# A change to a kernel

A Trainium2 kernel in Tile. Each change is traced through the code before it is run; then its result is given, and at the end why.

## The inputs

From the reference program:

~~~python
D_MODEL = 1024
BATCH = 1
SEQ = 1024
DEPTH = 1
RWKV_HEAD_DIM = 64
RWKV_DIM = D_MODEL // 2
RWKV_HEADS = RWKV_DIM // RWKV_HEAD_DIM
DECAY_LORA = 64
AAA_LORA = 64
GN_EPS = 64e-5
NSA_HEAD_DIM = 64
NSA_DIM = D_MODEL // 2
NSA_Q_HEADS = NSA_DIM // NSA_HEAD_DIM
NSA_KV_GROUPS = 2
NSA_GROUP_SIZE = NSA_Q_HEADS // NSA_KV_GROUPS
NSA_KV_DIM = NSA_KV_GROUPS * NSA_HEAD_DIM
CMP_BLOCK = 32
CMP_STRIDE = 16
CMP_HIDDEN = 256
SEL_BLOCK = 64
N_SELECT = 16
WINDOW = 512
Q_BLOCK = 128
ROPE_THETA = 500000.0
ROPE_DIM = NSA_HEAD_DIM // 4
MEM_LEN = 256
X_HEADS = 4
X_HEAD_DIM = D_MODEL // X_HEADS
D_FF = 2816
CONV_WIDTH = 3
LN_EPS = 1e-5
ALPHA = (2 * DEPTH) ** 0.25
BETA = (8 * DEPTH) ** -0.25
NEG = -1e30
BIG = 1e30
RWKV_COLS = 3 * RWKV_DIM + DECAY_LORA + AAA_LORA
NSA_COLS = NSA_DIM + 6 * NSA_KV_DIM + 3 * NSA_Q_HEADS
GATE_COLS = 2 * D_MODEL
N_IN = RWKV_COLS + NSA_COLS + GATE_COLS
kernel_name = 'hybrid_rwkv7_nsa_deepnorm_layer'
_first_inputs = setup_inputs
~~~

## The kernel

This version passes the check below. Parts that the changes do not touch are left out, as marked.

~~~python
import math
from contextlib import ExitStack
import numpy as np
import concourse.bass as bass
import concourse.tile as tile
from concourse import mybir
from concourse._compat import with_exitstack
F32 = mybir.dt.float32
F32R = mybir.dt.float32r
AF = mybir.ActivationFunctionType
OP = mybir.AluOpType
AX = mybir.AxisListType
PSUM = bass.MemoryType.PSUM
DRAM = bass.MemoryType.DRAM
P = 128
D = 1024
T = 1024
NT = T // P
HALF = 512
RC = 512
NSA0 = 3 * RC + 128
NSA_COLS = 512 + 6 * 128 + 24
GATE0 = NSA0 + NSA_COLS
FF = 2816
NF = FF // P
CH = 64
NC8 = HALF // CH
MEM = 256
ALPHA = 2.0 ** 0.25
LN_EPS = 1e-5
GN_EPS = 64e-5
DEC = math.exp(-0.5)
NEG = -1e30
X_SCALE = 256.0 ** -0.5
WUNIT = 1024
BRANCHES = (1, 2, 0)
AHEAD = 3
PB = 4
PSPLIT = "ggv"
FILL = (1, 0.9, 0.95, 0.95, 0.95, 0.95, 0.95, 0.95)
FILL0 = 0
PLAN = "mmmmmmmm" "aaaa" "a" "aaaammmm" "mmmmaaaa" "aaaa" "aa" "mmmmaama" "mmaa" "a" "maaammmm" + "aaaam" * 5
LAG = 3
GT = 8
XQ = 3
LC, LS = (2, 2)
GATES1 = (1, 1, 1, 1, 1, 1, 2, 4)
C_ONES = 0
C_GM = 128
C_M16 = 256
C_SCAN = 320
C_COS = C_SCAN + HALF
C_SIN = C_COS + P
C_CAU = C_SIN + P
C_TAIL = C_CAU + P
C_CMP = C_TAIL + P
C_CAUT = C_CMP + T
C_TAILT = C_CAUT + P
C_ANY = C_TAILT + P
C_HOT = C_ANY + 1
C_ID = C_HOT + 3
C_N = C_ID + P
# ... lines 63 to 81 left out
    half = 8
# ... lines 83 to 90 left out
def bc(ap, n):
    return ap[:, None, :].to_broadcast([ap.shape[0], n, ap.shape[1]])
class Act:
    def __init__(self, new, name, nk=8):
        self.h, self.l = [], []
        for a in range(2):
            self.h.append([new([P, 4, HALF], F32R, f"{name}h{a}{b}") for b in range(nk // 4)])
            self.l.append([new([P, 4, HALF], F32R, f"{name}l{a}{b}") for b in range(nk // 4)])
    def mov(self, k, half):
        return self.h[half][k // 4][:, k % 4, :], self.l[half][k // 4][:, k % 4, :]
    def sta(self, k, tt):
        half, q = divmod(tt, 4)
        s = slice(q * P, q * P + P)
        return self.h[half][k // 4][:, k % 4, s], self.l[half][k // 4][:, k % 4, s]
@with_exitstack
def layer_kernel(ctx: ExitStack, tc, I, out, cst):
    nc = tc.nc
    const = ctx.enter_context(tc.tile_pool(name="const", bufs=1))
    sm = ctx.enter_context(tc.tile_pool(name="sm", bufs=4))
    drp = ctx.enter_context(tc.tile_pool(name="drp", bufs=1, space=DRAM))
    cur = {}
    turn = {}
    def opened(name, side="left"):
        st = ExitStack()
        ctx.callback(st.close)
        return st, st.enter_context(tc.tile_pool(name=name, bufs=1, side=side, reuse_waits="tile"))
    def banks(name, **roles):
        if "psum" in cur:
            cur["psum"][0].close()
        st = ExitStack()
        ctx.callback(st.close)
        cur["psum"] = st, st.enter_context(tc.tile_pool(name=name, bufs=1, space=PSUM, reuse_waits="tile"))
        cur["banks"] = roles
    def stt(shape, dt=F32, name="st"):
        return cur["st"].tile(shape, dt, tag="st", name=name, bufs=cur["nst"])
    def b8(shape, dt=F32, name="b8"):
        if "plan" in cur:
            p, n = cur[next(cur["plan"])]
            return p.tile(shape, dt, tag="a8", name=name, bufs=n)
        return cur["b8"].tile(shape, dt, tag="a8", name=name, bufs=cur["n8"])
    def in_turn(key, xs):
        turn[key] = turn.get(key, -1) + 1
        return xs[turn[key] % len(xs)]
    def bank(role, name):
        b = in_turn(role, cur["banks"][role])
        return cur["psum"][1].tile([P, HALF], F32, tag=f"b{b}", name=name, bufs=1)
    def pg(name="pg"):
        return bank("g", name)
    def pss(name="pss"):
        return bank("s", name)
    def pst(name="pst"):
        return bank("t", name)
    def pso(name="pso"):
        return bank("o", name)
    V, S, G, PE, SP = nc.vector, nc.scalar, nc.gpsimd, nc.tensor, nc.sync
    ident = const.tile([P, P], F32, name="ident")
    SP.dma_start(ident, cst[:, C_ID:C_ID + P])
    _, wa = opened("wa", "right")
# ... lines 149 to 152 left out
    epsln = const.tile([P, 1], F32, name="epsln")
    V.memset(epsln, LN_EPS)
    epsgn = const.tile([P, 1], F32, name="epsgn")
    V.memset(epsgn, GN_EPS)
    def mm3(o, lh, ll, rh, rl, start, stop):
        PE.matmul(o, lh, rh, start=start, stop=False)
        PE.matmul(o, lh, rl, start=False, stop=False)
        PE.matmul(o, ll, rh, start=False, stop=stop)
    def split(src, h, l):
        S.activation(h, src, AF.Copy)
        V.tensor_sub(l, src, h.bitcast(F32))
    class W:
        def __init__(self, ku):
            self.ku, self.h, self.l = ku, [], []
        def at(self, k, c, m):
            u, q = divmod(k, self.ku)
            return self.h[u][:, q, c:c + m], self.l[u][:, q, c:c + m]
    def wload(pieces, kt=8):
        n = sum(p.shape[1] for p in pieces)
        w = W(min(kt, WUNIT // n))
        for k0 in range(0, kt, w.ku):
            ku = min(w.ku, kt - k0)
            wp = in_turn("w", cur["w"])
            raw = wp.tile([P, ku, n], F32, tag="raw", bufs=1, name="raw")
            h = wp.tile([P, ku, n], F32R, tag="wh", bufs=2, name="wh")
            l = wp.tile([P, ku, n], F32R, tag="wl", bufs=2, name="wl")
            o = 0
            for p in pieces:
                m = p.shape[1]
                SP.dma_start(raw[:, :, o:o + m], p[k0 * P:(k0 + ku) * P].rearrange("(k p) n -> p k n", p=P))
                o += m
            split(raw, h, l)
            w.h.append(h)
            w.l.append(l)
        return w
    def gemmT(o, w, cc, act, half, m=P, nk=8):
        for k in range(nk):
            mm3(o, *w.at(k, cc, m), *act.mov(k, half), k == 0, k == nk - 1)
    def gemmN(o, act, tt, w, cc, n, nk=8):
        for k in range(nk):
            mm3(o, *act.sta(k, tt), *w.at(k, cc, n), k == 0, k == nk - 1)
    def to_T(src, tt, act):
        half, q = divmod(tt, 4)
        for kh in range(2):
            pt = pst("toT").rearrange("p (k t) -> p k t", t=P)
            for k in range(4):
                PE.transpose(pt[:, k, :], src[:, (kh * 4 + k) * P:(kh * 4 + k + 1) * P], ident)
            sl = slice(q * P, q * P + P)
            split(pt, act.h[half][kh][:, :, sl], act.l[half][kh][:, :, sl])
    win = I["w_in"][0]
    x = I["x"][0]
    xT = Act(lambda sh, dt, n: xp.tile(sh, dt, name=n), "xT")
    xts = []
    def x_load(n):
        for _ in range(n):
            tt = len(xts)
            xt = p0.tile([P, D], F32, tag="xt", name="xt", bufs=6)
            SP.dma_start(xt, x[tt * P:(tt + 1) * P, :])
            xts.append(xt)
# ... lines 212 to 214 left out
    NV = 13 + 28 + 44 + 132 + 32
    pv = const.tile([P, NV], F32, name="pv")
# ... lines 217 to 222 left out
    for gi, grp in enumerate(groups):
        n = sum(r for _, r in grp)
        rows = p0.tile([P, P], F32, name=f"rows{gi}")
# ... lines 226 to 240 left out
    def pc(name, i):
        return pv[:, col[name] + i:col[name] + i + 1]
    ya = drp.tile([RC, T], F32, name="ya")
    yb = drp.tile([512, T], F32, name="yb")
    gscr = drp.tile([2048, T], F32, name="gscr")
    rawn = drp.tile([T, NSA_COLS], F32, name="rawn")
    cso = p0.tile([P, 2 * P], F32, name="cso")
    SP.dma_start(cso, cst[:, C_COS:C_CAU])
    def nsa_proj(cc, n, scale, nh, w=None, ahead=lambda tt: None):
        w = w or wload([win[:, NSA0 + cc:NSA0 + cc + n]])
        for tt in range(NT):
# ... lines 252 to 259 left out
            a = p0.tile([P, nh, 16], F32, name="rpa", tag="rpa", bufs=2)
            b = p0.tile([P, nh, 16], F32, name="rpb", tag="rpb", bufs=2)
# ... lines 262 to 266 left out
    rows_h = [slice(0, 64), slice(64, 128)]
    KHc = [const.tile([P, 64], F32R, name=f"KHc{g}") for g in range(2)]
    KLc = const.tile([67, 2, 64], F32R, name="KLc")
    VC = const.tile([P, 2, 130], F32R, name="VC")
# ... lines 271 to 274 left out
    def windows(cc, pe):
        blk = b8([P, 16, 2, 63], name="blk")
        for g in range(2):
            ev = p0.tile([P, 4, 2, 64], F32, name="ev", tag="ev", bufs=2)
# ... lines 279 to 291 left out
    def compress(bh, bl, w1, w2, is_k):
        ps = pg("cm")
# ... lines 294 to 299 left out
        w2s = sm.tile([P, 2, 64], F32, name="w2s", tag="w2s", bufs=1)
        SP.dma_start(w2s, I[w2][0].rearrange("(j p) d -> p j d", p=P))
        ps = pst("hT").rearrange("p (j i) -> p j i", i=256)
# ... lines 303 to 322 left out
    kscr = drp.tile([D, MEM], F32, name="kscr")
    vscr = drp.tile([MEM, D], F32, name="vscr")
    memh = p0.tile([P, 8, MEM], F32R, name="memh")
    meml = p0.tile([P, 8, MEM], F32R, name="meml")
    def mem_T():
        for mt in range(2):
            m = p0.tile([P, D], F32, tag="xt", name="mem", bufs=6)
            SP.dma_start(m, I["mem"][0][mt * P:(mt + 1) * P, :])
            for kh in range(2):
                pt = pst("mT").rearrange("p (k t) -> p k t", t=P)
                for k in range(4):
                    PE.transpose(pt[:, k, :], m[:, (kh * 4 + k) * P:(kh * 4 + k + 1) * P], ident)
                ms = slice(mt * P, mt * P + P)
                split(pt, memh[:, kh * 4:kh * 4 + 4, ms], meml[:, kh * 4:kh * 4 + 4, ms])
    def mem_k(j):
        w = wload([I["xa_wk"][0][:, j * 256:(j + 1) * 256]])
        for q in range(2):
            ps = pg("mk")
            for k in range(8):
                mm3(ps[:, :MEM], *w.at(k, q * P, P), memh[:, k], meml[:, k], k == 0, k == 7)
            t = stt([P, MEM], name="mks")
            S.activation(t, ps[:, :MEM], AF.Copy)
            SP.dma_start(kscr[j * 256 + q * P:j * 256 + q * P + P, :], t)
    def mem_v(j):
        w = wload([I["xa_wv"][0][:, j * 256:(j + 1) * 256]])
        for mt in range(2):
            ms = slice(mt * P, mt * P + P)
            ps = pg("mv")
            for k in range(8):
                mm3(ps[:, :256], memh[:, k, ms], meml[:, k, ms], *w.at(k, 0, 256), k == 0, k == 7)
            t = stt([P, 256], name="mvs")
            S.activation(t, ps[:, :256], AF.Copy)
            SP.dma_start(vscr[ms, j * 256:(j + 1) * 256], t)
# ... lines 356 to 360 left out
    om = const.tile([P, 17], F32, name="om")
# ... lines 362 to 365 left out
    hbias = const.tile([P, 8], F32, name="hbias")
# ... lines 367 to 386 left out
    def gate_parts():
        while gq:
            j = gq.pop(0)
            w = wload([win[:, GATE0 + j * P:GATE0 + (j + 1) * P]])
            for half in range(2):
# ... lines 392 to 396 left out
                t = cur["st"].tile([P, HALF], F32, tag="gst", name="gst", bufs=1)
# ... lines 398 to 400 left out
    gates = gate_parts()
    def gate_chunk(n=16):
        for _ in range(n):
            next(gates, None)
    scope0.close()
    r_scope, rp = opened("rp")
    cur.update(st=rp, w=[wa])
    banks("ps1", g=[0, 1], s=[2, 3, 6], b=[4], c=[5], o=[7])
    csr = rp.tile([P, C_COS], F32, name="csr")
    SP.dma_start(csr, cst[:, 0:C_COS])
    ones = csr[:, C_ONES:C_ONES + P]
    gmask = csr[:, C_GM:C_GM + P]
    lw = rp.tile([P, RC], F32, name="lw")
    SP.dma_start(lw[0:64, :], I["rwkv_w2"][0])
    SP.dma_start(lw[64:128, :], I["rwkv_a2"][0])
    def e2(name):
        return rp.tile([P, HALF], F32, tag="e", name=name, bufs=9)
    def ex(name):
        return rp.tile([P, HALF], F32, tag="ex", name=name, bufs=6)
    def et(name):
        return rp.tile([P, HALF], F32, tag="et", name=name, bufs=2)
    def ey(name):
        return rp.tile([P, HALF], F32, tag="ey", name=name, bufs=2)
    def ew(name):
        return rp.tile([P, HALF], F32, tag="ew", name=name, bufs=2)
    def ec(name):
        return rp.tile([P, HALF], F32, tag="ec", name=name, bufs=2)
    def k4(name, dt=F32):
        return rp.tile([P, NC8, 2, CH], dt, tag="k4", name=name, bufs=8)
    def k8(name):
        return rp.tile([P, NC8, 2, 2, CH], F32, tag="k8", name=name, bufs=2)
    def kd(name):
        return rp.tile([P, NC8, 2, CH], F32, tag="kd", name=name, bufs=2)
    LO = rp.tile([P, T], F32, name="LO")
    def shifted(ps, dst, idx, half, last):
        S.activation(dst, ps, AF.Identity, scale=om[:, idx:idx + 1])
        V.scalar_tensor_tensor(dst[:, 1:HALF], ps[:, 0:HALF - 1], pc("rwkv_mu", idx), dst[:, 1:HALF], op0=OP.mult, op1=OP.add)
        if half == 0:
            V.tensor_copy(last, ps[:, HALF - 1:HALF])
        else:
            V.scalar_tensor_tensor(dst[:, 0:1], last, pc("rwkv_mu", idx), dst[:, 0:1], op0=OP.mult, op1=OP.add)
    def project(w, cc, idx, dsts):
        last = sm.tile([P, 1], F32, name="last", tag="last", bufs=4)
        for half in range(2):
            ps = pg("prj")
            gemmT(ps, w, cc, xT, half)
            shifted(ps, dsts[half], idx, half, last)
    def inv_norm(sq, bank_, tile_, scale, eps):
        ps = bank_("vs")
        for b in range(4):
            PE.matmul(ps[:, 2 * b:2 * b + 2], sq[:, b * P:(b + 1) * P], ones[:, 0:P:64], start=True, stop=True)
        rs = sm.tile([P, 8], F32, name="rs", tag="rs", bufs=2)
        if eps is None:
            V.tensor_scalar(rs, ps[:, 0:8], scale, 1e-24, op0=OP.mult, op1=OP.max)
            S.activation(rs, rs, AF.Sqrt)
        else:
            S.activation(rs, ps[:, 0:8], AF.Sqrt, scale=scale, bias=eps)
        V.reciprocal(rs, rs)
        w = tile_("w")
        S.activation(w.rearrange("p (a d) -> p a d", d=64), rs[:, :, None].to_broadcast([P, 8, 64]), AF.Copy)
        ps = bank_("bc")
        for b in range(4):
            PE.transpose(ps[:, b * P:(b + 1) * P], w[:, b * P:(b + 1) * P], ident)
        return ps
    zvs = {}
    def rwkv_half(hp, half, X):
        Xr, Xk, Xv = X
        AG, CU, ET, E2, E3 = (e2(n) for n in ("AG", "CU", "ET", "E2", "E3"))
        lo = LO[:, half * HALF:(half + 1) * HALF]
        cs_ = slice(hp * P, hp * P + P)
        ps = pss("pw")
# ... lines 472 to 474 left out
        S.activation(E3, ps, AF.Tanh, scale=0.5, bias=hbias[:, hp:hp + 1])
        G.tensor_scalar(E3, E3, 0.5, 0.5, op0=OP.mult, op1=OP.add)
        S.activation(AG, ps2, AF.Tanh, scale=0.5, bias=hbias[:, 4 + hp:5 + hp])
        G.tensor_scalar(AG, AG, 0.5, 0.5, op0=OP.mult, op1=OP.add)
        r8 = lambda a: a.rearrange("p (c t) -> p c t", t=CH)
        V.tensor_tensor_scan(CU, csr[:, C_SCAN:C_SCAN + HALF], E3, 0.0, op0=OP.mult, op1=OP.add)
        S.activation(ET, CU, AF.Exp, scale=-DEC)
        S.activation(E2, CU, AF.Exp, scale=DEC)
        G.tensor_tensor(E3, CU, E3, op=OP.subtract)
        S.activation(E3, E3, AF.Exp, scale=-DEC)
        TMP, KKN = e2("TMP"), e2("KKN")
        S.activation(TMP, Xk, AF.Square, scale=pc("rwkv_k_k", hp))
        ps = inv_norm(TMP, pss, ew, 64.0, None)
        V.scalar_tensor_tensor(KKN, Xk, pc("rwkv_k_k", hp), ps, op0=OP.mult, op1=OP.mult)
        KP, BH, KH = e2("KP"), e2("BH"), e2("KH")
        S.activation(KP, AG, AF.Identity, scale=pc("rwkv_k_a", hp), bias=om[:, 13 + hp:14 + hp])
        G.tensor_tensor(KP, KP, Xk, op=OP.mult)
        V.tensor_tensor(BH, KKN, AG, op=OP.mult)
        V.tensor_tensor(BH, BH, E2, op=OP.mult)
        V.tensor_tensor(KH, KP, E2, op=OP.mult)
        WC = sm.tile([P, NC8, 1], F32, name="WC", tag="WC", bufs=3)
        G.tensor_copy(WC, r8(ET)[:, :, CH - 1:CH])
        BB, KB_ = e2("BB"), e2("KB")
        wc = r8(ET)[:, :, CH - 1:CH].to_broadcast([P, NC8, CH])
        G.tensor_tensor(r8(BB), r8(BH), wc, op=OP.mult)
        G.tensor_tensor(r8(KB_), r8(KH), wc, op=OP.mult)
        TMP, BV = e2("TMP2"), ec("BV")
        V.scalar_tensor_tensor(TMP, Xr, pc("rwkv_r_k", hp), KP, op0=OP.mult, op1=OP.mult)
        ps = pss("pbo")
        PE.matmul(ps, ones, TMP, start=True, stop=True)
        V.scalar_tensor_tensor(BV, ps, 64.0, Xv, op0=OP.mult, op1=OP.mult)
        AMR = k8("AMR")
        for h, rw in enumerate(rows_h):
            V.scalar_tensor_tensor(AMR[rw, :, 0, h, :], r8(KKN[rw]), -1.0, r8(E3[rw]), op0=OP.mult, op1=OP.mult)
            V.tensor_tensor(AMR[rw, :, 1, h, :], r8(Xr[rw]), r8(ET[rw]), op=OP.mult)
        GB, KS, SV, ZV = k4("GB"), k4("KS"), k4("SV"), k4("ZV")
        zvs[hp, half] = ZV
        if half == 0:
            for h, rw in enumerate(rows_h):
                G.memset(ZV[rw, 0, h, :], 0.0)
        for j in range(2):
            ps = pss("gb").rearrange("p (c a t) -> p c a t", a=2, t=CH)
            for ci in range(4):
                c = 4 * j + ci
# ... lines 519 to 526 left out
            for h in range(2):
                rx = rows_h[1 - h]
                m = gmask[rx].rearrange("p (a t) -> p a t", a=2)[:, None].to_broadcast([64, 4, 2, CH])
                V.tensor_tensor(AMR[rx, 4 * j:4 * j + 4, :, h, :], ps[rx], m, op=OP.mult)
        for src, flip, dsts in ((BB, 0, (KS,)), (KB_, 1, (KS,)), (Xv, 1, (ZV, SV))):
            ps = pss("tr").rearrange("p (c n) -> p c n", n=P)
            for c in range(4):
                PE.transpose(ps[:, c, :], src[:, c * P:(c + 1) * P], ident)
            if src is Xv:
                mv = sm.tile([P, 4, 2], F32, name="vm", tag="vm", bufs=2)
                V.tensor_reduce(mv, ps.rearrange("p c (h d) -> p c h d", h=2), axis=AX.X, op=OP.add)
            for q, rq in enumerate(rows_h):
                for h in range(2):
                    ro = rows_h[1 - h] if flip else rows_h[h]
                    for dst in dsts:
                        o, i = dst[ro, q:NC8:2, h, :], ps[rq, :, h * 64:h * 64 + 64]
                        if src is Xv:
                            m = mv[rq, :, h][:, :, None].to_broadcast([64, 4, 64])
                            V.scalar_tensor_tensor(o, m, -1.0 / 64, i, op0=OP.mult, op1=OP.add)
                        else:
                            S.activation(o, i, AF.Copy)
        LT = GB[:, :, 0, :]
        d1 = drp.tile([8, NC8, 16, 16], F32, name="d1", tag="d1", bufs=2)
        d2 = drp.tile([2, 8, NC8, 16, 16], F32, name="d2", tag="d2", bufs=2)
# ... lines 551 to 554 left out
        LB = rp.tile([64, 16, 16], F32, name="LB", tag="LB", bufs=1)
        SP.dma_start(LB, d1.rearrange("a c s t -> (a c) s t"))
        DB = rp.tile([64, 2, 16, 16], F32, name="DB", tag="DB", bufs=1)
        G.memset(DB[:, 0], 0.0)
        G.memset(DB[:, 0].rearrange("p a b -> p (a b)")[:, 0:256:17], 1.0)
        tmp = rp.tile([64, 240], F32, name="stmp", tag="stmp", bufs=1)
# ... lines 561 to 566 left out
        UU, DD, EE = r8(et("UU")), r8(et("DD")), kd("EE")
        QQ = UU
        G.memset(DD, 0.0)
        G.memset(EE, 0.0)
        for hb in range(8):
            r0 = (hb // 4) * 64 + (hb % 4) * 16
            cc = (hb % 4) * 16
            for w in range(2):
                SP.dma_start((DD, EE[:, :, hb // 4, :])[w][r0:r0 + 16, :, cc:cc + 16], d2[w, hb].rearrange("c s t -> s c t"))
        G.tensor_tensor(UU, LT, bc(csr[:, C_M16:C_M16 + 64], NC8), op=OP.mult)
        yield
        ps = bank("b", "q1").rearrange("p (c d) -> p c d", d=CH)
        for c in range(NC8):
            for rw in rows_h:
                PE.matmul(ps[rw, c, :], UU[rw, c], DD[rw, c], start=True, stop=True)
        S.activation(QQ, ps, AF.Copy)
        ps = bank("b", "d1").rearrange("p (c d) -> p c d", d=CH)
        for c in range(NC8):
            for h in range(2):
                a = slice(h * 64, h * 64 + 32)
                PE.matmul(ps[a, c, 0:32], EE[a, c, h, 0:32], QQ[a, c, 0:32], start=True, stop=True)
        for h in range(2):
            a = slice(h * 64, h * 64 + 32)
            V.tensor_tensor(DD[a, :, 0:32], DD[a, :, 0:32], ps[a, :, 0:32], op=OP.add)
        ps = bank("b", "e1").rearrange("p (c d) -> p c d", d=CH)
        for c in range(NC8):
            for h, rw in enumerate(rows_h):
                PE.matmul(ps[rw, c, :], QQ[rw, c], EE[rw, c, h], start=True, stop=True)
        for h, rw in enumerate(rows_h):
            V.tensor_tensor(EE[rw, :, h], EE[rw, :, h], ps[rw], op=OP.add)
        ps = bank("b", "q2").rearrange("p (c d) -> p c d", d=CH)
        for c in range(NC8):
            for h in range(2):
                a, b = slice(h * 64, h * 64 + 32), slice(h * 64 + 32, h * 64 + 64)
                PE.matmul(ps[b, c, 0:32], LT[a, c, 32:64], DD[a, c, 0:32], start=True, stop=True)
        for h in range(2):
            b = slice(h * 64 + 32, h * 64 + 64)
            S.activation(QQ[b, :, 0:32], ps[b, :, 0:32], AF.Copy)
        ps = bank("b", "e2").rearrange("p (c d) -> p c d", d=CH)
        for c in range(NC8):
            for h in range(2):
                a, b = slice(h * 64, h * 64 + 32), slice(h * 64 + 32, h * 64 + 64)
                PE.matmul(ps[a, c, 0:32], QQ[b, c, 0:32], EE[b, c, h, 32:64], start=True, stop=True)
        for h in range(2):
            a = slice(h * 64, h * 64 + 32)
            V.tensor_copy(EE[a, :, h, 32:64], ps[a, :, 0:32])
        yield
        nxt = zvs.get((hp, half + 1))
        pair = lambda t: t.rearrange("p h d -> p (h d)")
        for c in range(NC8):
            ps = bank("c", "x")
            PE.matmul(ps[:, 0:P], pair(AMR[:, c, 0]), pair(ZV[:, c]), start=True, stop=True)
            XS = sm.tile([P, P], F32, name="XS", tag="XS", bufs=2)
            V.tensor_copy(XS, ps[:, 0:P])
            ps = bank("c", "sa")
            PE.matmul(ps[:, 0:P], pair(EE[:, c]), XS, start=True, stop=True)
            V.tensor_copy(SV[0:64, c, 0, :], ps[0:64, 0:64])
            S.activation(SV[64:128, c, 1, :], ps[64:128, 64:128], AF.Copy)
            if not (half == 1 and c == NC8 - 1):
                ps = bank("c", "z")
                PE.matmul(ps[:, 0:P], pair(KS[:, c]), pair(SV[:, c]), start=True, stop=True)
                for h, rw in enumerate(rows_h):
                    dst = ZV[rw, c + 1, h, :] if c < NC8 - 1 else nxt[rw, 0, h, :]
                    V.scalar_tensor_tensor(dst, ZV[rw, c, h, :], WC[rw, c, :], ps[rw, h * 64:h * 64 + 64], op0=OP.mult, op1=OP.add)
        psy = pso("psy")
        for c in range(NC8):
# ... lines 633 to 637 left out
        Y = ey("Y")
        S.activation(Y, psy, AF.Copy)
        Y2 = ey("Y2")
        S.activation(Y2, Y, AF.Square)
        ps = inv_norm(Y2, pso, ew, 1.0, epsgn)
        V.tensor_tensor(Y, Y, ps, op=OP.mult)
        S.activation(Y, Y, AF.Identity, scale=pc("rwkv_gn_g", hp), bias=pc("rwkv_gn_b", hp))
        G.tensor_tensor(Y, Y, BV, op=OP.add)
        SP.dma_start(ya[hp * P:(hp + 1) * P, half * HALF:(half + 1) * HALF], Y)
    def wc_(a, n=P):
        return win[:, a:a + n]
    def piece(a):
        return wload([wc_(a)]), 0
    project(*piece(3 * RC), 12, [LO[:, 0:HALF], LO[:, HALF:T]])
    S.activation(LO[0:64, :], LO[0:64, :], AF.Tanh)
    Xs, its = {}, {}
    def pre(i):
        hp, half = divmod(i, 2)
        if half == 0:
            Xs[hp] = [[ex(f"X{a}{j}") for j in range(3)] for a in range(2)]
            for j in range(3):
                project(*piece(j * RC + hp * P), j * 4 + hp, [Xs[hp][a][j] for a in range(2)])
        its[i] = rwkv_half(hp, half, Xs[hp][half])
        next(its[i])
    pre(0)
    pre(1)
    next(its[0])
    for i in range(8):
        with tc.high_priority(offset=100000):
            next(its[i], None)
            if i < 7:
                next(its[i + 1])
        if i < 6:
            pre(i + 2)
        for _ in range(GATES1[i]):
            gate_chunk()
# ... lines 674 to 677 left out
    mkr = npl.tile([P, C_ANY - C_CAU], F32R, name="mkr")
    idr = npl.tile([P, P], F32R, name="idr")
    V.tensor_copy(idr, ident)
    flags = npl.tile([P, 4], F32, name="flags")
# ... lines 682 to 685 left out
    KL = npl.tile([67, 2, 2, T], F32R, name="KL")
    for br, cc in enumerate((768, 1024)):
        kl_ = b8([P, NT, P], name="kld")
        G.dma_start(kl_, rawn[:, cc:cc + P].rearrange("(a p) c -> p a c", p=P))
        KHt = npl.tile([P, 2, T], F32R, name=f"KHt{br}")
# ... lines 691 to 703 left out
        VV = npl.tile([P, NT, 2, 129], F32R, name=f"VV{br}")
# ... lines 705 to 712 left out
    def queries(qb):
        qr = stt([P, 4, 2, 64], name="qr")
        src = rawn[qb * P:(qb + 1) * P, 0:512].rearrange("t (g r d) -> g t r d", g=2, r=4)
        for g in range(2):
            SP.dma_start(qr[:, :, g, :], src[g])
        gr = sm.tile([P, 8, 3], F32, name="gr", tag="gr", bufs=3)
        SP.dma_start(gr, rawn[qb * P:(qb + 1) * P, 1280:1304].rearrange("t (h c) -> t h c", c=3))
        S.activation(gr, gr, AF.Exp, scale=-1.0)
        V.tensor_scalar(gr, gr, 1.0, None, op0=OP.add)
# ... lines 722 to 724 left out
        ps = pst("qT").rearrange("p (r t) -> p r t", t=P)
        for r in range(4):
            PE.transpose(ps[:, r, :], qr[:, r].rearrange("p g d -> p (g d)"), ident)
        Q = npl.tile([P, 8, P], F32R, tag="q", bufs=2, name="Q")
        Q2 = b8([67, 2, 4, P], F32R, name="Q2")
        for g, rw in enumerate(rows_h):
# ... lines 731 to 735 left out
    def span(qb, br):
        lo = max(0, qb - 4) if br == 2 else 0
        return lo, 1 if br == 0 else qb + 1 - lo
    nms = [npl.tile([P, 4, 67], F32R, name=f"nm{i}") for i in range(2)]
    for t_ in nms:
        V.memset(t_.bitcast(F32), 0.0)
    def maxima(qb, g, Q, Q2):
        pad = in_turn("nm", nms)
        nm = pad[:, :, 64:67]
        for br in (1, 2, 0):
# ... lines 746 to 749 left out
            if nk > HALF:
                part = sm.tile([P, 2, 4], F32, name="part", tag="part", bufs=3)
# ... lines 752 to 777 left out
        ps = pst("row")
# ... lines 779 to 782 left out
    def weights(qb, g, br, kb, Q, Q2):
# ... lines 784 to 797 left out
        hl = npl.tile([P, 4, P], F32R, tag="ph", bufs=PB, name="ph")
        h = hl[:kw]
        l = npl.tile([P, 4, P], F32R, tag="pl", bufs=PB, name="pl") if br else hl[64:128]
        e = npl.tile([P, 4, P], F32, tag="pe", bufs=3, name="pe")[:kw]
# ... lines 802 to 808 left out
    LTURN = [G.tensor_tensor if c == "g" else V.tensor_tensor for c in PSPLIT]
    def values(qb, g, br, kb, h, l, po, gr, O):
# ... lines 811 to 813 left out
        due = [f for n, f in late if n <= 0]
# ... lines 815 to 826 left out
        t = npl.tile([65, HALF], F32, name="po1", tag="po1", bufs=2)
# ... lines 828 to 830 left out
    def combined(qb, g, br, t, gr, O):
        ps = pst("poT")[:, 0:260].rearrange("p (r n) -> p r n", n=65)
        for r in range(4):
            PE.transpose(ps[:, r, :], t[:, r * P:(r + 1) * P], ident[0:65, 0:65])
        rs = sm.tile([P, 4], F32, name="prs", tag="prs", bufs=4)
# ... lines 836 to 838 left out
        first = br == BRANCHES[0]
        o = d if first else npl.tile([P, 4, 64], F32, name="po2", tag="po2", bufs=2)
# ... lines 841 to 845 left out
    def stored(qb, O):
        ps = pst("oT")
        for k in range(4):
            PE.transpose(ps[:, k * P:(k + 1) * P], O[:, 2 * k:2 * k + 2, :].rearrange("p h d -> p (h d)"), ident)
        t = stt([P, 4, P], name="o1")
        S.activation(t, ps.rearrange("p (k t) -> p k t", t=P), AF.Copy)
        cur["upper"] = qb <= 4
        S.dma_start(yb[:, qb * P:(qb + 1) * P].rearrange("(k p) t -> p k t", p=P), t)
    macc = []
    def y_load(src, half, y, new):
        for k in range(4):
            t = new([P, HALF], name="yld")
            SP.dma_start(t, src[k * P:(k + 1) * P, half * HALF:(half + 1) * HALF])
            split(t, y.h[half][0][:, k], y.l[half][0][:, k])
    def y_act(yp):
        return Act(lambda sh, dt, n: yp.tile(sh, dt, tag=n, bufs=1, name=n), "y", nk=4)
    def gate_load(i, k, half, new):
        gt = new([P, HALF], name="gl")
        (S if i else SP).dma_start(gt, gscr[i * D + k * P:i * D + (k + 1) * P, half * HALF:(half + 1) * HALF])
        return gt
    def fillers():
# ... lines 867 to 870 left out
        ml = lambda sh, name: npl.tile(sh, F32, tag="ml", bufs=2, name=name)
        y = y_act(yp)
        macc.extend([yp.tile([P, 4, HALF], F32, name=f"macc{a}{b}") for b in range(2)] for a in range(2))
        for half in range(2):
# ... lines 875 to 914 left out
    def fill(n):
        owed[0] += n
        while owed[0] >= 1:
            next(more, None)
            owed[0] -= 1
    qs = {NT - 1: queries(NT - 1)}
    outs = {}
    def blocks(qb, g):
        if g == 0:
            outs[qb] = npl.tile([P, 8, 64], F32, tag="O", bufs=2, name="O")
        Q, Q2, gr = qs[qb]
        for br in BRANCHES:
            po = pso("po")
            for kb in range(span(qb, br)[1]):
                pend.append((qb, g, br, kb, *weights(qb, g, br, kb, Q, Q2), po, gr, outs[qb]))
                if len(pend) > AHEAD:
                    values(*pend.pop(0))
                yield
    pend = []
    items = [(qb, g) for qb in reversed(range(NT)) for g in range(2)]
    for _ in maxima(NT - 1, 0, *qs[NT - 1][:2]):
# ... lines 936 to 940 left out
        gen = iter(()) if nq is None else maxima(nq, ng, *qs[nq][:2])
        nb = sum(span(qb, br)[1] for br in BRANCHES)
        did = 0
        for z, _ in enumerate(blocks(qb, g)):
# ... lines 945 to 948 left out
        for _ in gen:
# ... lines 950 to 955 left out
    ml = lambda sh, name: npl.tile(sh, F32, tag="ph", bufs=PB, name=name)
# ... lines 957 to 967 left out
    _, mp = opened("mp")
    _, wb = opened("wb")
    _, sp = opened("sp")
# ... lines 971 to 976 left out
    def merged(half, k, m):
        mh, ml = mT.h[half][k // 4][:, k % 4, :], mT.l[half][k // 4][:, k % 4, :]
        S.activation(mh, m, AF.Copy, scale=0.5)
        V.scalar_tensor_tensor(ml, m, 0.5, mh.bitcast(F32), op0=OP.mult, op1=OP.subtract)
# ... lines 981 to 984 left out
        ps = pg("mg")
        gemmT(ps, w[j], (k % 2) * P, y, 0, nk=4)
        V.scalar_tensor_tensor(g, g, 1.0, ps, op0=OP.add, op1=OP.mult)
# ... lines 988 to 990 left out
    _, ap_ = opened("ap")
    cur["a"] = ap_, 9
    def layer_norm(acc, gname, bname, dst):
# ... lines 994 to 996 left out
        def rows(tt):
            r = acc[tt // 2][:, tt % 2, :]
            bs = sm.tile([P, 2, 6], F32, name="bs", tag="bs", bufs=2)
            mv = sm.tile([P, 3], F32, name="mv", tag="mv", bufs=2)
# ... lines 1001 to 1013 left out
        return rows
    def residual(src, order):
        acc = [b8([P, 2, D], name="acc") for _ in range(4)]
        for i in order:
            SP.dma_start(acc[i], src[i * 256:(i + 1) * 256, :].rearrange("(a p) d -> p a d", p=P))
        return acc
    def out_proj(a, wname, res, gname, bname, dst=None, order=range(NT)):
        acc = residual(res, [tt // 2 for tt in order[::2]])
        norm = layer_norm(acc, gname, bname, dst)
        nT = Act(b8, "nT")
        def add(w, j, tt):
            ps = pg("op")
            gemmN(ps[:, :256], a, tt, w, 0, 256)
            v = acc[tt // 2][:, tt % 2, j * 256:(j + 1) * 256]
            V.scalar_tensor_tensor(v, v, ALPHA, ps[:, :256], op0=OP.mult, op1=OP.add)
# ... lines 1029 to 1044 left out
    x1 = drp.tile([T, D], F32, name="x1")
    x1T, _ = out_proj(mT, "mix_w_o", x, "ln1_g", "ln1_b", x1, order=(4, 5, 6, 7, 0, 1, 2, 3))
    qh = [b8([P, 2, T], F32R, f"xqh{h}") for h in range(4)]
    ql = [b8([P, 2, T], F32R, f"xql{h}") for h in range(4)]
    def x_query(h):
        w = wload([I["xa_wq"][0][:, h * 256:(h + 1) * 256]])
        for half in range(2):
            for q in range(2):
                ps = pg("xq")
                gemmT(ps, w, q * P, x1T, half)
                hs = slice(half * HALF, (half + 1) * HALF)
                split(ps, qh[h][:, q, hs], ql[h][:, q, hs])
    def x_front(h, half):
        ps = []
        for q2 in range(2):
# ... lines 1060 to 1064 left out
            nm = sm.tile([P, 4], F32, name="xnm", tag="xnm", bufs=3)
# ... lines 1066 to 1074 left out
    def x_back(h, half, ps):
        PT = []
# ... lines 1077 to 1106 left out
        for half in range(2):
# ... lines 1108 to 1115 left out
    wup, wdn = I["ffn_w_up"][0], I["ffn_w_down"][0]
    def conv(ps, half, ci, last):
        c = stt([P, HALF], name="cv")
        S.activation(c, ps, AF.Identity, scale=pc("cw2", ci), bias=pc("ffn_conv_b", ci))
        for s, nme in ((1, "cw1"), (2, "cw0")):
            V.scalar_tensor_tensor(c[:, s:], ps[:, :HALF - s], pc(nme, ci), c[:, s:], op0=OP.mult, op1=OP.add)
            if half:
                V.scalar_tensor_tensor(c[:, 0:s], last[:, 2 - s:2], pc(nme, ci), c[:, 0:s], op0=OP.mult, op1=OP.add)
        if not half:
            V.tensor_copy(last, ps[:, HALF - 2:HALF])
        return c
    f = 0
    for n in (2, 4, 4, 4, 4, 4):
        done = f + n == NF
# ... lines 1130 to 1132 left out
        for i in range(n):
            w = wload([wup[:, (f + i) * P:(f + i + 1) * P], wup[:, FF + (f + i) * P:FF + (f + i + 1) * P]])
            gt = b8([P, 2, T], F32R, "gT")
            last = [sm.tile([P, 2], F32, name="cl", tag="cl", bufs=6) for _ in range(2)]
# ... lines 1137 to 1147 left out
        def add(w, j, tt):
            ps = pg("dn")
            ts_ = slice(tt * P, tt * P + P)
            for k in range(n):
                mm3(ps, gts[k][:, 0, ts_], gts[k][:, 1, ts_], *w.at(k, 0, HALF), k == 0, k == n - 1)
            v = acc[tt // 2][:, tt % 2, j * HALF:(j + 1) * HALF]
            V.scalar_tensor_tensor(v, v, 1.0 if f else ALPHA, ps, op0=OP.mult, op1=OP.add)
# ... lines 1155 to 1167 left out
_INS = ['x', 'mem', 'w_in', 'rwkv_mu', 'rwkv_w0', 'rwkv_w2', 'rwkv_a0', 'rwkv_a2', 'rwkv_k_k', 'rwkv_k_a',
# ... lines 1169 to 1171 left out
def kernel(**inputs):
# ... lines 1173 to 1176 left out
    for name in _INS:
        a = np.ascontiguousarray(inputs[name])
        arrays[f"in_{name}_dram"] = a
        aps[name] = nc.dram_tensor(f"in_{name}_dram", a.shape, mybir.dt.from_np(a.dtype), kind="ExternalInput").ap()
    arrays["in_const_dram"] = shape_constants()
    cst = nc.dram_tensor("in_const_dram", (P, C_N), F32, kind="ExternalInput").ap()
    out = nc.dram_tensor("out_0_dram", (1, T, D), F32, kind="ExternalOutput").ap()
# ... lines 1184 to 1188 left out
~~~

## The check

Each version is built for the chip and then run in the instruction-level simulator with its race detector on. The run must end, and the outputs must be finite and agree with the reference within bounds. A version can fail by a data race, a semaphore race, a deadlock, NaN or inf, wrong values, a read of memory that it has not written, or a refusal by the build. The simulator fills memory that was never written with NaN and refuses most reads of bytes that still belong to an earlier tile. Tile gives a tile its slot at its first write; tiles of one tag take their slots in the order in which the code first writes them, while other ready work may be reordered; a deadlock over slots is found when the kernel is built.

## Change 1, to the kernel above

~~~diff
--- before.py
+++ after.py
@@ -43,6 +43,8 @@
 LAG = 3
 GT = 8
 XQ = 3
+L_DENSE = 0.69
+L_SUBST = 28
 LC, LS = (2, 2)
 GATES1 = (1, 1, 1, 1, 1, 1, 2, 4)
 C_ONES = 0
@@ -443,9 +445,12 @@
         last = sm.tile([P, 1], F32, name="last", tag="last", bufs=4)
         for half in range(2):
             ps = pg("prj")
-            gemmT(ps, w, cc, xT, half)
-            shifted(ps, dsts[half], idx, half, last)
-    def inv_norm(sq, bank_, tile_, scale, eps):
+            for k in range(8):
+                mm3(ps, *w.at(k, cc, P), *xT.mov(k, half), k == 0, k == 7)
+                if k == 7:
+                    shifted(ps, dsts[half], idx, half, last)
+                yield L_DENSE, 0
+    def norm_sums(sq, bank_, tile_, scale, eps):
         ps = bank_("vs")
         for b in range(4):
             PE.matmul(ps[:, 2 * b:2 * b + 2], sq[:, b * P:(b + 1) * P], ones[:, 0:P:64], start=True, stop=True)
@@ -458,13 +463,19 @@
         V.reciprocal(rs, rs)
         w = tile_("w")
         S.activation(w.rearrange("p (a d) -> p a d", d=64), rs[:, :, None].to_broadcast([P, 8, 64]), AF.Copy)
+        return w
+    def norm_back(w, bank_):
         ps = bank_("bc")
         for b in range(4):
             PE.transpose(ps[:, b * P:(b + 1) * P], w[:, b * P:(b + 1) * P], ident)
         return ps
     zvs = {}
-    def rwkv_half(hp, half, X):
-        Xr, Xk, Xv = X
+    r8 = lambda a: a.rearrange("p (c t) -> p c t", t=CH)
+    pair = lambda t: t.rearrange("p h d -> p (h d)")
+    class Half:
+        pass
+    def operands(i):
+        u, (hp, half) = units[i], divmod(i, 2)
         AG, CU, ET, E2, E3 = (e2(n) for n in ("AG", "CU", "ET", "E2", "E3"))
         lo = LO[:, half * HALF:(half + 1) * HALF]
         cs_ = slice(hp * P, hp * P + P)
@@ -476,15 +487,20 @@
         G.tensor_scalar(E3, E3, 0.5, 0.5, op0=OP.mult, op1=OP.add)
         S.activation(AG, ps2, AF.Tanh, scale=0.5, bias=hbias[:, 4 + hp:5 + hp])
         G.tensor_scalar(AG, AG, 0.5, 0.5, op0=OP.mult, op1=OP.add)
-        r8 = lambda a: a.rearrange("p (c t) -> p c t", t=CH)
         V.tensor_tensor_scan(CU, csr[:, C_SCAN:C_SCAN + HALF], E3, 0.0, op0=OP.mult, op1=OP.add)
         S.activation(ET, CU, AF.Exp, scale=-DEC)
         S.activation(E2, CU, AF.Exp, scale=DEC)
         G.tensor_tensor(E3, CU, E3, op=OP.subtract)
         S.activation(E3, E3, AF.Exp, scale=-DEC)
+        yield 1.3, 0.5
+        while not have(projections, hp):
+            yield 0, 0.5
+        Xr, Xk, Xv = Xs[hp][half]
         TMP, KKN = e2("TMP"), e2("KKN")
         S.activation(TMP, Xk, AF.Square, scale=pc("rwkv_k_k", hp))
-        ps = inv_norm(TMP, pss, ew, 64.0, None)
+        w = norm_sums(TMP, pss, ew, 64.0, None)
+        yield 1.0, 4.5
+        ps = norm_back(w, pss)
         V.scalar_tensor_tensor(KKN, Xk, pc("rwkv_k_k", hp), ps, op0=OP.mult, op1=OP.mult)
         KP, BH, KH = e2("KP"), e2("BH"), e2("KH")
         S.activation(KP, AG, AF.Identity, scale=pc("rwkv_k_a", hp), bias=om[:, 13 + hp:14 + hp])
@@ -498,20 +514,23 @@
         wc = r8(ET)[:, :, CH - 1:CH].to_broadcast([P, NC8, CH])
         G.tensor_tensor(r8(BB), r8(BH), wc, op=OP.mult)
         G.tensor_tensor(r8(KB_), r8(KH), wc, op=OP.mult)
-        TMP, BV = e2("TMP2"), ec("BV")
+        TMP = e2("TMP2")
         V.scalar_tensor_tensor(TMP, Xr, pc("rwkv_r_k", hp), KP, op0=OP.mult, op1=OP.mult)
-        ps = pss("pbo")
-        PE.matmul(ps, ones, TMP, start=True, stop=True)
-        V.scalar_tensor_tensor(BV, ps, 64.0, Xv, op0=OP.mult, op1=OP.mult)
+        u.X, u.KKN, u.E3, u.ET, u.BH, u.KH, u.BB, u.KB, u.TMP, u.WC = (Xr, Xk, Xv), KKN, E3, ET, BH, KH, BB, KB_, TMP, WC
+        yield 0.5, 6.0
+    def couplings(me):
+        u, (hp, half) = units[me], divmod(me, 2)
+        (Xr, Xk, Xv), KKN, E3, ET, BH, KH, BB, KB_, TMP = u.X, u.KKN, u.E3, u.ET, u.BH, u.KH, u.BB, u.KB, u.TMP
         AMR = k8("AMR")
         for h, rw in enumerate(rows_h):
             V.scalar_tensor_tensor(AMR[rw, :, 0, h, :], r8(KKN[rw]), -1.0, r8(E3[rw]), op0=OP.mult, op1=OP.mult)
             V.tensor_tensor(AMR[rw, :, 1, h, :], r8(Xr[rw]), r8(ET[rw]), op=OP.mult)
         GB, KS, SV, ZV = k4("GB"), k4("KS"), k4("SV"), k4("ZV")
-        zvs[hp, half] = ZV
+        u.AMR, u.GB, u.KS, u.SV, u.ZV = AMR, GB, KS, SV, ZV
         if half == 0:
             for h, rw in enumerate(rows_h):
                 G.memset(ZV[rw, 0, h, :], 0.0)
+        yield 0, 5.0
         for j in range(2):
             ps = pss("gb").rearrange("p (c a t) -> p c a t", a=2, t=CH)
             for ci in range(4):
@@ -528,23 +547,7 @@
                 rx = rows_h[1 - h]
                 m = gmask[rx].rearrange("p (a t) -> p a t", a=2)[:, None].to_broadcast([64, 4, 2, CH])
                 V.tensor_tensor(AMR[rx, 4 * j:4 * j + 4, :, h, :], ps[rx], m, op=OP.mult)
-        for src, flip, dsts in ((BB, 0, (KS,)), (KB_, 1, (KS,)), (Xv, 1, (ZV, SV))):
-            ps = pss("tr").rearrange("p (c n) -> p c n", n=P)
-            for c in range(4):
-                PE.transpose(ps[:, c, :], src[:, c * P:(c + 1) * P], ident)
-            if src is Xv:
-                mv = sm.tile([P, 4, 2], F32, name="vm", tag="vm", bufs=2)
-                V.tensor_reduce(mv, ps.rearrange("p c (h d) -> p c h d", h=2), axis=AX.X, op=OP.add)
-            for q, rq in enumerate(rows_h):
-                for h in range(2):
-                    ro = rows_h[1 - h] if flip else rows_h[h]
-                    for dst in dsts:
-                        o, i = dst[ro, q:NC8:2, h, :], ps[rq, :, h * 64:h * 64 + 64]
-                        if src is Xv:
-                            m = mv[rq, :, h][:, :, None].to_broadcast([64, 4, 64])
-                            V.scalar_tensor_tensor(o, m, -1.0 / 64, i, op0=OP.mult, op1=OP.add)
-                        else:
-                            S.activation(o, i, AF.Copy)
+            yield 1.6, 1.0
         LT = GB[:, :, 0, :]
         d1 = drp.tile([8, NC8, 16, 16], F32, name="d1", tag="d1", bufs=2)
         d2 = drp.tile([2, 8, NC8, 16, 16], F32, name="d2", tag="d2", bufs=2)
@@ -565,7 +568,6 @@
         G.tensor_copy(DB[:, 1], DB[:, 0].rearrange("p a b -> p b a"))
         SP.dma_start(d2.rearrange("w a c s t -> (a c) w (s t)"), DB.rearrange("p w s t -> p w (s t)"))
         UU, DD, EE = r8(et("UU")), r8(et("DD")), kd("EE")
-        QQ = UU
         G.memset(DD, 0.0)
         G.memset(EE, 0.0)
         for hb in range(8):
@@ -574,12 +576,43 @@
             for w in range(2):
                 SP.dma_start((DD, EE[:, :, hb // 4, :])[w][r0:r0 + 16, :, cc:cc + 16], d2[w, hb].rearrange("c s t -> s c t"))
         G.tensor_tensor(UU, LT, bc(csr[:, C_M16:C_M16 + 64], NC8), op=OP.mult)
-        yield
+        u.UU, u.DD, u.EE, u.clock = UU, DD, EE, clock[0] + L_SUBST
+        for src, flip, dsts in ((BB, 0, (KS,)), (KB_, 1, (KS,)), (Xv, 1, (ZV, SV))):
+            ps = pss("tr").rearrange("p (c n) -> p c n", n=P)
+            for c in range(4):
+                PE.transpose(ps[:, c, :], src[:, c * P:(c + 1) * P], ident)
+            if src is Xv:
+                mv = sm.tile([P, 4, 2], F32, name="vm", tag="vm", bufs=2)
+                V.tensor_reduce(mv, ps.rearrange("p c (h d) -> p c h d", h=2), axis=AX.X, op=OP.add)
+            for q, rq in enumerate(rows_h):
+                for h in range(2):
+                    ro = rows_h[1 - h] if flip else rows_h[h]
+                    for dst in dsts:
+                        o, v = dst[ro, q:NC8:2, h, :], ps[rq, :, h * 64:h * 64 + 64]
+                        if src is Xv:
+                            m = mv[rq, :, h][:, :, None].to_broadcast([64, 4, 64])
+                            V.scalar_tensor_tensor(o, m, -1.0 / 64, v, op0=OP.mult, op1=OP.add)
+                        else:
+                            S.activation(o, v, AF.Copy)
+            yield 0.5, 0.8
+        if me >= 2:
+            while not outputs_[me - 2].done:
+                yield 0, 0.5
+        u.BV = ec("BV")
+        ps = pss("pbo")
+        PE.matmul(ps, ones, TMP, start=True, stop=True)
+        V.scalar_tensor_tensor(u.BV, ps, 64.0, Xv, op0=OP.mult, op1=OP.mult)
+        yield 1.1, 0
+    def inverse(i):
+        u = units[i]
+        UU, DD, EE, LT = u.UU, u.DD, u.EE, u.GB[:, :, 0, :]
+        QQ = UU
         ps = bank("b", "q1").rearrange("p (c d) -> p c d", d=CH)
         for c in range(NC8):
             for rw in rows_h:
                 PE.matmul(ps[rw, c, :], UU[rw, c], DD[rw, c], start=True, stop=True)
         S.activation(QQ, ps, AF.Copy)
+        yield 0.8, 1.2
         ps = bank("b", "d1").rearrange("p (c d) -> p c d", d=CH)
         for c in range(NC8):
             for h in range(2):
@@ -588,12 +621,14 @@
         for h in range(2):
             a = slice(h * 64, h * 64 + 32)
             V.tensor_tensor(DD[a, :, 0:32], DD[a, :, 0:32], ps[a, :, 0:32], op=OP.add)
+        yield 0.5, 1.2
         ps = bank("b", "e1").rearrange("p (c d) -> p c d", d=CH)
         for c in range(NC8):
             for h, rw in enumerate(rows_h):
                 PE.matmul(ps[rw, c, :], QQ[rw, c], EE[rw, c, h], start=True, stop=True)
         for h, rw in enumerate(rows_h):
             V.tensor_tensor(EE[rw, :, h], EE[rw, :, h], ps[rw], op=OP.add)
+        yield 0.8, 0.8
         ps = bank("b", "q2").rearrange("p (c d) -> p c d", d=CH)
         for c in range(NC8):
             for h in range(2):
@@ -602,6 +637,7 @@
         for h in range(2):
             b = slice(h * 64 + 32, h * 64 + 64)
             S.activation(QQ[b, :, 0:32], ps[b, :, 0:32], AF.Copy)
+        yield 0.5, 1.0
         ps = bank("b", "e2").rearrange("p (c d) -> p c d", d=CH)
         for c in range(NC8):
             for h in range(2):
@@ -610,24 +646,33 @@
         for h in range(2):
             a = slice(h * 64, h * 64 + 32)
             V.tensor_copy(EE[a, :, h, 32:64], ps[a, :, 0:32])
-        yield
-        nxt = zvs.get((hp, half + 1))
-        pair = lambda t: t.rearrange("p h d -> p (h d)")
+        yield 0.5, 1.2
+    def recurrence(i):
+        u, (hp, half) = units[i], divmod(i, 2)
+        AMR, EE, KS, SV, ZV, WC = u.AMR, u.EE, u.KS, u.SV, u.ZV, u.WC
         for c in range(NC8):
             ps = bank("c", "x")
             PE.matmul(ps[:, 0:P], pair(AMR[:, c, 0]), pair(ZV[:, c]), start=True, stop=True)
             XS = sm.tile([P, P], F32, name="XS", tag="XS", bufs=2)
             V.tensor_copy(XS, ps[:, 0:P])
+            yield 0.3, 1.2
             ps = bank("c", "sa")
             PE.matmul(ps[:, 0:P], pair(EE[:, c]), XS, start=True, stop=True)
             V.tensor_copy(SV[0:64, c, 0, :], ps[0:64, 0:64])
             S.activation(SV[64:128, c, 1, :], ps[64:128, 64:128], AF.Copy)
+            yield 0.3, 1.4
             if not (half == 1 and c == NC8 - 1):
                 ps = bank("c", "z")
                 PE.matmul(ps[:, 0:P], pair(KS[:, c]), pair(SV[:, c]), start=True, stop=True)
+                while c == NC8 - 1 and not couplings_[i + 1].done:
+                    yield 0, 0.5
                 for h, rw in enumerate(rows_h):
-                    dst = ZV[rw, c + 1, h, :] if c < NC8 - 1 else nxt[rw, 0, h, :]
+                    dst = ZV[rw, c + 1, h, :] if c < NC8 - 1 else units[i + 1].ZV[rw, 0, h, :]
                     V.scalar_tensor_tensor(dst, ZV[rw, c, h, :], WC[rw, c, :], ps[rw, h * 64:h * 64 + 64], op0=OP.mult, op1=OP.add)
+                yield 0.3, 1.8
+    def outputs(i):
+        u, (hp, half) = units[i], divmod(i, 2)
+        AMR, GB, SV, ZV = u.AMR, u.GB, u.SV, u.ZV
         psy = pso("psy")
         for c in range(NC8):
             for h, rw in enumerate(rows_h):
@@ -635,42 +680,72 @@
         for c in range(NC8):
             for h, rw in enumerate(rows_h):
                 PE.matmul(psy[rw, c * CH:(c + 1) * CH], SV[rw, c, h, :], GB[rw, c, 1, :], start=False, stop=c == NC8 - 1)
+        u.out = True
         Y = ey("Y")
         S.activation(Y, psy, AF.Copy)
         Y2 = ey("Y2")
         S.activation(Y2, Y, AF.Square)
-        ps = inv_norm(Y2, pso, ew, 1.0, epsgn)
+        yield 2.8, 2.5
+        w = norm_sums(Y2, pso, ew, 1.0, epsgn)
+        yield 1.0, 4.0
+        ps = norm_back(w, pso)
         V.tensor_tensor(Y, Y, ps, op=OP.mult)
         S.activation(Y, Y, AF.Identity, scale=pc("rwkv_gn_g", hp), bias=pc("rwkv_gn_b", hp))
-        G.tensor_tensor(Y, Y, BV, op=OP.add)
+        G.tensor_tensor(Y, Y, u.BV, op=OP.add)
         SP.dma_start(ya[hp * P:(hp + 1) * P, half * HALF:(half + 1) * HALF], Y)
+        yield 0.5, 0
     def wc_(a, n=P):
         return win[:, a:a + n]
     def piece(a):
         return wload([wc_(a)]), 0
-    project(*piece(3 * RC), 12, [LO[:, 0:HALF], LO[:, HALF:T]])
-    S.activation(LO[0:64, :], LO[0:64, :], AF.Tanh)
-    Xs, its = {}, {}
-    def pre(i):
-        hp, half = divmod(i, 2)
-        if half == 0:
-            Xs[hp] = [[ex(f"X{a}{j}") for j in range(3)] for a in range(2)]
-            for j in range(3):
-                project(*piece(j * RC + hp * P), j * 4 + hp, [Xs[hp][a][j] for a in range(2)])
-        its[i] = rwkv_half(hp, half, Xs[hp][half])
-        next(its[i])
-    pre(0)
-    pre(1)
-    next(its[0])
-    for i in range(8):
-        with tc.high_priority(offset=100000):
-            next(its[i], None)
-            if i < 7:
-                next(its[i + 1])
-        if i < 6:
-            pre(i + 2)
-        for _ in range(GATES1[i]):
-            gate_chunk()
+    clock = [0.0]
+    units = [Half() for _ in range(8)]
+    Xs = {}
+    class Task:
+        def __init__(self, gen, may=lambda: True, urgent=False):
+            self.gen, self.may, self.urgent, self.started, self.done, self.due = gen, may, urgent, False, False, 0.0
+        def ready(self):
+            if not self.started:
+                self.started = self.may()
+                self.due = max(self.due, clock[0])
+            return self.started and self.due <= clock[0]
+        def step(self):
+            with tc.high_priority(offset=100000) if self.urgent else ExitStack():
+                r = next(self.gen, None)
+            if r is None:
+                self.done = True
+            else:
+                clock[0] += r[0]
+                self.due = clock[0] + r[1]
+    have = lambda tasks, i: tasks[i].done
+    def decays():
+        yield from project(*piece(3 * RC), 12, [LO[:, 0:HALF], LO[:, HALF:T]])
+        S.activation(LO[0:64, :], LO[0:64, :], AF.Tanh)
+    def projected(hp):
+        Xs[hp] = [[ex(f"X{a}{j}") for j in range(3)] for a in range(2)]
+        for j in (1, 0, 2):
+            yield from project(*piece(j * RC + hp * P), j * 4 + hp, [Xs[hp][a][j] for a in range(2)])
+    def gates_timed():
+        for _ in gates:
+            yield L_DENSE, 0
+    first = Task(decays())
+    projections = [Task(projected(hp), (lambda hp=hp: first.done if hp == 0 else couplings_[2 * hp - 1].done)) for hp in range(4)]
+    operands_ = [Task(operands(i), (lambda i=i: first.done if i == 0 else couplings_[i - 1].done)) for i in range(8)]
+    couplings_ = [Task(couplings(i), (lambda i=i: operands_[i].done and (i < 1 or inverses[i - 1].done) and (i < 2 or hasattr(units[i - 2], "out")))) for i in range(8)]
+    inverses = [Task(inverse(i), (lambda i=i: couplings_[i].done and clock[0] >= units[i].clock), True) for i in range(8)]
+    recurrences = [Task(recurrence(i), (lambda i=i: inverses[i].done), True) for i in range(8)]
+    outputs_ = [Task(outputs(i), (lambda i=i: recurrences[i].done)) for i in range(8)]
+    wide = Task(gates_timed())
+    classes = (recurrences, outputs_, inverses, couplings_, operands_, [first], projections, [wide])
+    with tc.manual_schedule(engines={mybir.EngineType.PE}):
+        while not all(t.done for t in outputs_):
+            for tasks in classes:
+                t = next((t for t in tasks if not t.done), None)
+                if t is not None and t.ready():
+                    t.step()
+                    break
+            else:
+                clock[0] += 0.25
     r_scope.close()
     n_scope, npl = opened("npl")
     cur.update(st=npl, nst=2, b8=npl, n8=2, w=[wa])
~~~

### Trace

1. The diff, hunk by hunk.
 - Constants: `L_DENSE = 0.69`, `L_SUBST = 28`, used only by a build-time clock.
 - `project`: becomes a generator. `ps = pg("prj")` (banks 0 and 1) is now held over eight yields, and `shifted` runs at k == 7.
 - `inv_norm` is split into `norm_sums` (vs bank, `rs`, an `ew` tile) and `norm_back` (bc bank).
 - `rwkv_half` is split into `operands` (tag `e`, `WC`), `couplings` (`k8`, `k4`, `et`, `kd`, `d1`, `d2`, `ec`), `inverse` (bank 4), `recurrence` (bank 5, `XS`) and `outputs` (bank 7, `ey`, `ew`).
 - The `tr` transposes move after the substitution DMAs, and `BV` moves to the end of `couplings`.
 - Driver: `Task` objects with `may` conditions, picked by class priority, under `tc.manual_schedule` on PE. Gates run one `next` at a time as `wide`, the last class; `GATES1` chunks are no longer used.

2. Tag `e`, 9 slots, 13 tiles per half. AG, CU, ET, E2, E3, TMP, KKN, KP, BH fill nine. KH is tenth; CU's last reader is the E3 subtract, so a slot is free. BB uses TMP's slot, KB AG's, TMP2 E2's. The eight survivors are read last in `couplings(i)`, and `operands(i)` may start only when `couplings_[i - 1].done`. The count holds.

3. Tags `k8` (2), `k4` (8), `kd` (2), `et` (2). Does half i+2 reuse a slot too early? `couplings(i)` needs `inverses[i - 1].done`, which covers UU and DD, and `hasattr(units[i - 2], "out")`. `u.out = True` stands after the psy matmuls, the last readers of AMR, GB, SV and ZV; EE and KS end in `recurrence(i-2)`, which precedes that. Two halves live: 2, 8, 2, 2. It fits.

4. `WC`, 3 slots. `operands(i)` requires `couplings(i-1)` done, which waited for `outputs_[i - 3].done`. Live: i-2, i-1, i. `ec`, 2 slots: `while not outputs_[me - 2].done` precedes `u.BV = ec("BV")`. `ey`: `outputs` is sequential. `ew`: at most one live tile from `operands` and one from `outputs`, 2 slots. All four are closed by those lines.

5. `ZV` across halves. At c = 7 of an even half, `units[i + 1].ZV` is written after `while c == NC8 - 1 and not couplings_[i + 1].done`. That coupling needs `operands_[i + 1]`, `inverses[i]` (done), `units[i - 1].out` and `outputs_[i - 1]`, none of which needs `recurrence(i)`. No cycle exists at build level. Bank 5 stays held meanwhile, but only recurrences use it. At half 1, c = 7 the block is skipped, so index 8 is never reached.

6. `ex`, 6 slots. `projected(hp)` needs `couplings_[2 * hp - 1].done`; the X readers of the previous pair are all issued by then. `operands(2hp)` polls `have(projections, hp)` before reading `Xs`, so names exist before reads.

7. Banks across yields. The `s` tiles (2, 3, 6) are each consumed inside one step. The `g` role has `g=[0, 1]`, each tag `bufs=1`, and `project` allocates one per half, in strict turn. Who else draws on it? `gate_parts` is partly left out. Its printed shape is a `wload` per j, two halves, and a gst tile after each half's sum; `gate_chunk(n=16)` takes 16 nexts, matching 2 halves × 8 k, and `gates_timed` charges `L_DENSE` per next, the same cost as one `mm3` k-step in `project`. The dense role in `ps1` is `g`. So a gate bank is evidently held from k = 0 to k = 7 across nexts. Formerly chunks of 16 ended at a boundary; now any next may be the last before another task.

8. Question: can a projection start while a gate sum is open? The Python clock decides.
 - `first`: 16 × 0.69 = 11.04. `operands(0)`: 12.34. Projection 0: 48 steps to 45.46, with polls in between. `wide` is never chosen there, since the projection is always due.
 - Then `wide` 1 step (46.15), norm_sums to 47.15, due 51.65: 7 more (8). Next yield due 58.48: 9 more (17). `couplings(0)`: gaps of 8, 2, 2, 2, 2, 2 bring it to 35, ending at 76.91, with `u.clock` 98.17.
 - `operands(1)`: 1, 7, 9 (52). Idle until 98.17: 10 (62). `inverse(0)`: five gaps of 2 (72), done at 108.34.
 - `recurrence(0)` and `couplings(1)` interleave: counts 74, 77, 79, 81, 83, 84, 85, 87. `couplings(1)` ends at 127.19.
 - `operands(2)` steps to 128.49, a recurrence step to 128.79, and then `projections[1]`, whose `may` is `couplings_[1].done`, outranks `wide`.
 So 87 nexts have passed: 5 gates of 16, plus 7 of the next gate's first half. If the gate sum began on a boundary, k = 7 is still unissued. `GATES1` sums to 12 chunks, 192 nexts, so gates are not exhausted at 87.

9. Consequence. Let the open gate tile be in bank b. The projection's half 0 takes bank 1-b by turn. Half 1 takes bank b, a new tile of tag `b{b}` with one slot. Its first write, the k = 0 matmul, needs the gate tile released. That release needs the gate's last `mm3` and its evacuation. Those are traced only when `wide` next runs, and `projections[1]` is due at once after every yield, so all 48 of its steps come before `wide`.

10. Could the scheduler pull the gate's last matmul forward? `tc.manual_schedule(engines={mybir.EngineType.PE})` takes PE out of its hands and, by name, keeps PE in the written order. The gate matmul stands behind the projection matmul that waits for it: a cycle, found when the kernel is built. With `project` as a block and gates in whole chunks, no gate was open there.

11. Other places. Weights: the gate holds one of two `wh`/`wl` slots and the projection cycles through the other. `r_scope.close()` comes when `outputs_` are done; `GATES1`'s former 192 nexts have probably run out by then. PSUM bits: each group starts with `start=True` in its own bank, so the Trainium skill's rule that one first_mm clears another group's bits does not bite. PE writes only PSUM and GpSimd gets no PSUM operand.

12. Weighing. Slots of `e`, `k4`, `k8`, `kd`, `ec` and `WC` close. The open item is the gate accumulator suspended in a one-slot bank while a higher-priority projection needs both `g` banks. It does not depend on run-time timing, since the order is fixed at build; it rests on the unseen yield inside `gate_parts`, for which 16 nexts per chunk and `L_DENSE` speak. The forecast is a slot deadlock at build.

Verdict before the run: it deadlocks (chance of passing: 23 in 100).

### Result

The version deadlocked.

~~~text
DeadlockException: Deadlock detected!
Tile gr_9842 (needed by I-9843, InstDMACopy from kernel.py::794) is waiting for a slot of tag 'gr' (without tag= or offset=, a tile's tag is its name) of pool 'sm' (bufs=3); all of that tag's slots are held by gr_8118, gr_8562, gr_9256.
Tile EE_4435 (needed by I-4437, InstMemset from kernel.py::572) is waiting for a slot of tag 'kd' of pool 'rp' (bufs=2); all of that tag's slots are held by EE_3062, EE_3606.
Tile DD_4434 (needed by I-4436, InstMemset from kernel.py::571) is waiting for a slot of tag 'et' of pool 'rp' (bufs=2); all of that tag's slots are held by DD_3605, UU_3604.
Tile wh_3803 (needed by I-3806, InstActivation from kernel.py::164) is waiting for a slot of tag 'wh' (without tag= or offset=, a tile's tag is its name) of pool 'wa' (bufs=2); all of that tag's slots are held by wh_3512, wh_3716.
Tile raw_3972 (needed by I-3975, InstDMACopy from kernel.py::184) is waiting for a slot of tag 'raw' (without tag= or offset=, a tile's tag is its name) of pool 'wa' (bufs=1); all of that tag's slots are held by raw_3802.
Tile ZV_4269 (needed by I-4270, InstMemset from kernel.py::532) is waiting for a slot of tag 'k4' of pool 'rp' (bufs=8); all of that tag's slots are held by GB_2924, GB_3446, KS_2925, KS_3447, SV_2926, SV_3448, ZV_2927, ZV_3449.
Tile prj_3762 (needed by I-3763, InstMatmult from kernel.py::160) is waiting for a slot of tag 'b0' of pool 'ps1' (bufs=1); all of that tag's slots are held by gt_3517.
Tile DB_4971 (needed by I-4972, InstMemset from kernel.py::561) is waiting for a slot of tag 'DB' (without tag= or offset=, a tile's tag is its name) of pool 'rp' (bufs=1); all of that tag's slots are held by DB_4397.
If the tiles on a line above must be live at the same time, raise bufs= for their tag or give some of them another tag.
  line 1259, in kernel: with tile.TileContext(nc) as tc:
~~~

## Trying a fix

Steps 8 to 10 found it: prj_3762 wants tag b0, held by gt_3517, a gate sum left open at the 87th next. Its wh_3512 and the projection's wh_3716 fill 'wh'. A projection must start only between gates. The driver's exit, too, does not look whether a gate is open.

~~~diff
--- before.py
+++ after.py
@@ -726,9 +726,12 @@
         for j in (1, 0, 2):
             yield from project(*piece(j * RC + hp * P), j * 4 + hp, [Xs[hp][a][j] for a in range(2)])
+    gated = [0]
     def gates_timed():
         for _ in gates:
+            gated[0] = (gated[0] + 1) % 16
             yield L_DENSE, 0
+        gated[0] = 0
     first = Task(decays())
-    projections = [Task(projected(hp), (lambda hp=hp: first.done if hp == 0 else couplings_[2 * hp - 1].done)) for hp in range(4)]
+    projections = [Task(projected(hp), (lambda hp=hp: gated[0] == 0 and (first.done if hp == 0 else couplings_[2 * hp - 1].done))) for hp in range(4)]
     operands_ = [Task(operands(i), (lambda i=i: first.done if i == 0 else couplings_[i - 1].done)) for i in range(8)]
     couplings_ = [Task(couplings(i), (lambda i=i: operands_[i].done and (i < 1 or inverses[i - 1].done) and (i < 2 or hasattr(units[i - 2], "out")))) for i in range(8)]
@@ -739,5 +742,5 @@
     classes = (recurrences, outputs_, inverses, couplings_, operands_, [first], projections, [wide])
     with tc.manual_schedule(engines={mybir.EngineType.PE}):
-        while not all(t.done for t in outputs_):
+        while not (wide.done and all(t.done for t in outputs_)):
             for tasks in classes:
                 t = next((t for t in tasks if not t.done), None)
~~~

At 87 nexts the projection is refused, so `wide` runs nine more and closes the gate. A started projection outranks `wide`, so no gate opens inside it. The reset to 0 guards against endless waiting, should `gates` be exhausted with the count not at 0, and the exit test leaves no sum open. No slot is added. The risk is that the left-out yields are not sixteen per gate, though `gate_chunk` speaks for it, or that PE's fixed order hides a second fault. Chance of passing: 82 in 100.

The patched version passed the check.

The run confirms that closing the gate first removes the build deadlock; the patched version was not run on a chip. The patch cures the fault but orders more than it must: at 87, one step closes the likely half sum, eight more finish the gate. So a projection also waits out the gate's second half before it may start, though no sum is open between the two halves. Sixteen yields per gate guesses at left-out lines. The exit test, the other place, was not tested alone, and no run shows a sum open at the old exit.

## Why change 1 failed

The rule is that a one-slot bank returns only after its tile's last user, so in a fixed engine order no instruction that writes the bank's next tile may stand before one that the earlier tile's release still waits for. It comes from slot allocation and from PE's written order under `manual_schedule`. Before the change, `project` ran as one block and gates went in chunks of 16 nexts, likely two whole sums. The patch cures the fault for the check.

On a chip. The build stops while the instructions are being ordered, so no program exists and nothing reaches a chip.

The trace in hindsight. The forecast was right, by the right cause. Steps 8 to 10 decided it: 87 = 5 × 16 + 7 recounts from the yields, and the message shows the bank of step 9 held as it says.

Steps 7 and 8 rested on the partly left-out `gate_parts`, and step 10 on the name `manual_schedule`; the result agrees with them. Step 11's "192 nexts have probably run out by then" was a guess that neither run settles, since the patched version waits for `wide.done` at its exit. The slot counts of `e`, `k4`, `k8`, `kd`, `et`, `ec` and `WC` stand unchanged in the patched version.

Three details are loose, and none bears on the result. Step 3's "Two halves live: 2, 8, 2, 2" fits `k8`, `k4` and `kd`; two slots of `et` hold only one half's `UU` and `DD`, which suffices because `couplings(i)` waits for `inverses[i - 1].done`. Step 1 holds the bank "over eight yields"; it is seven, since `shifted` reads the bank before the eighth. Step 11's "in its own bank" is too broad, since `norm_sums` starts four groups in one bank, each closed by its single matmul.

To carry over. When blocks of matmuls become generators interleaved by priority in a fixed PE order, check at each point where one can be suspended whether it holds a one-slot PSUM bank that a higher-priority task will need before it resumes.
